# A change to a kernel

A Trainium2 kernel in Tile for eight cores. Each change is traced through the code before it is run; then its result is given, and at the end why.

## The inputs

From the reference program:

~~~python
D_MODEL = 1024
BATCH = 1
SEQ = 256
DEPTH = 1
PLE_DIM = 256
SGU_CHUNK = 128
SGU_GROUPS = 8
SGU_WIDTH = D_MODEL
SGU_GROUP_DIM = SGU_WIDTH // SGU_GROUPS
ATT_HEADS = 16
HEAD_DIM = 64
ATT_WIDTH = ATT_HEADS * HEAD_DIM
MOBA_BLOCK = 256
MOBA_TOPK = 3
Q_CHUNK = 64
REL_BUCKETS = 32
REL_MAX_DIST = 1024
D_FF = 4 * D_MODEL
EPS = 1e-6
SPLITS = (SGU_WIDTH, SGU_WIDTH, ATT_WIDTH, ATT_WIDTH, ATT_WIDTH, D_MODEL, D_MODEL)
IN_COLS = sum(SPLITS)
kernel_name = "hybrid_gmlp_moba_gated_block"
_gather_blocks = jax.vmap(jax.vmap(lambda blocks, idx: blocks[idx]))
_drawn_inputs = setup_float32
def setup_float32(seed: int = 0) -> dict:
    key = jax.random.key(0)
    ks = jax.random.split(key, 20)
    f32 = jnp.float32
    nrm = lambda k, shape, s: jax.random.normal(k, shape, f32) * s
    L = DEPTH
    return {
        "x": nrm(ks[0], (BATCH, SEQ, D_MODEL), 1.0),
        "p": nrm(ks[1], (DEPTH, BATCH, SEQ, PLE_DIM), 1.0),
        "norm_mix_g": 1.0 + nrm(ks[2], (L, D_MODEL), 0.05),
        "w_in": nrm(ks[3], (L, D_MODEL, IN_COLS), D_MODEL ** -0.5),
        "w_sgu_spatial": nrm(ks[4], (L, SGU_GROUPS, SGU_CHUNK, SGU_CHUNK), SGU_CHUNK ** -0.5),
        "b_sgu_spatial": 1.0 + nrm(ks[5], (L, SGU_GROUPS, SGU_CHUNK), 0.1),
        "ln_v_g": 1.0 + nrm(ks[6], (L, SGU_WIDTH), 0.05),
        "ln_v_b": nrm(ks[7], (L, SGU_WIDTH), 0.02),
        "rel_bias": nrm(ks[8], (REL_BUCKETS, ATT_HEADS), 0.5),
        "w_out": nrm(ks[9], (L, D_MODEL, D_MODEL), D_MODEL ** -0.5),
        "norm_ffn_g": 1.0 + nrm(ks[10], (L, D_MODEL), 0.05),
        "w_ff1": nrm(ks[11], (L, D_MODEL, D_FF), D_MODEL ** -0.5),
        "w_ff2": nrm(ks[12], (L, D_FF, D_MODEL), D_FF ** -0.5),
        "norm_ple_g": 1.0 + nrm(ks[13], (L, D_MODEL), 0.05),
        "w_ple_gate": nrm(ks[14], (L, D_MODEL, D_MODEL), D_MODEL ** -0.5),
        "w_ple_proj": nrm(ks[15], (L, PLE_DIM, D_MODEL), PLE_DIM ** -0.5),
        "norm_final_g": 1.0 + nrm(ks[16], (D_MODEL,), 0.05),
    }
def setup_float32(seed=0):
    import zlib
    import numpy as np
    out = dict(_drawn_inputs(seed))
    spreads = {}
    factors = {'ln_v_g': 4.606, 'ln_v_b': 8.0, 'norm_ple_g': 25.019}
    for name, (base, spread) in spreads.items():
        noise = np.random.default_rng([zlib.crc32(name.encode()), seed]).standard_normal(out[name].shape)
        drawn = base * np.exp(spread * noise) if base else spread * noise
        out[name] = __import__('jax').numpy.asarray(drawn.astype(out[name].dtype))
    for name, factor in factors.items():
        out[name] = (out[name] * factor).astype(out[name].dtype)
    return out
def setup_inputs():
    return {k: jnp.asarray(v).astype(jnp.bfloat16) for k, v in setup_float32(0).items()}
~~~

## The kernel

This version passes the check below.

~~~python
import numpy as np
import ml_dtypes
import concourse.bass as bass
from concourse import mybir
from concourse.replica_groups import get_hbm_peer
BF = mybir.dt.bfloat16
F32 = mybir.dt.float32
ALU = mybir.AluOpType
ACTF = mybir.ActivationFunctionType
AX = mybir.AxisListType
EngineType = mybir.EngineType
G = [list(range(8))]
EPS = 1e-6
NEG = -1e30
CORES = ("core_a", "core_b", "hbm")
def input_shard_spec():
    return {
        "w_sgu_spatial": (None, CORES, None, None),
        "b_sgu_spatial": (None, CORES, None),
        "ln_v_g": (None, CORES),
        "ln_v_b": (None, CORES),
        "rel_bias": (None, CORES),
        "w_out": (None, None, CORES),
        "norm_ffn_g": (None, CORES),
        "w_ff1": (None, None, CORES),
        "w_ff2": (None, CORES, None),
        "w_ple_proj": (None, None, CORES),
    }
def bucket_of(n):
    if n < 16:
        return n
    nf = np.float32(n)
    v = np.log(nf / np.float32(16)) / np.float32(np.log(64.0)) * np.float32(16)
    return min(16 + int(v), 31)
def consts():
    oh = np.zeros((33, 384), np.float32)
    for m in range(384):
        d = 255 - m
        oh[bucket_of(d) if d >= 0 else 32, m] = 1
    return oh
def kernel(tc, ins, outs):
    nc = tc.nc
    out = outs[0]
    oh_d = nc.inline_tensor(consts().astype(ml_dtypes.bfloat16), name="onehot_c")
    with (
        tc.sbuf_pool(name="sb", bufs=1) as sb,
        tc.psum_pool(name="pp", bufs=7) as pp,
        tc.manual_schedule(engines={EngineType.PE, EngineType.Activation, EngineType.DVE, EngineType.SP}),
    ):
        def ps(shape=(128, 512), dt=F32):
            return pp.tile(list(shape), dt, tag="ps", name="ps")
        def bcast(stream, out_ap, in_ap, **kw):
            with tc.collective(replica_groups=G, shared_outs=[out_ap], sems=1, stream=stream) as cc:
                (recv,) = cc.sems
                inc = cc.remote_dma_broadcast_einops(out_ap, in_ap, remote_sem=recv, **kw)
                cc.wait_inc(recv, inc, acquire=[out_ap])
        def swap(stream, outs2, in_ap):
            with tc.collective(replica_groups=G, shared_outs=[outs2], sems=1, stream=stream) as cc:
                (recv,) = cc.sems
                for arm in tc.SwitchCoreId([EngineType.Pool], n=128):
                    peer = get_hbm_peer(arm.pa)
                    for h in range(2):
                        pr = slice(64 * h, 64 * h + 64)
                        cc.remote_dma(outs2[pr, h, :], in_ap[pr, :], remote_sem=recv, pid=peer.peer_pid,
                                      routing_id=peer.peer_routing_id, dma_engine_mask=peer.peer_dma_mask)
                cc.wait_inc(recv, 32, acquire=[outs2])
        def after(dma, *insts):
            for i in insts:
                tc.add_manual_dep(dma.ins, i.ins.name,
                                  mybir.DependencyInfo(mybir.DependencyClass.Sync, mybir.DependencyReason.DATA),
                                  reason="queue order")
        xs = sb.tile([128, 2, 1024], BF, name="xs")
        ident = sb.tile([128, 128], BF, name="ident")
        vec = sb.tile([32, 128], BF, name="vec")
        tab = sb.tile([33, 2], BF, name="tab")
        oh = sb.tile([33, 384], BF, name="oh")
        jrev = sb.tile([128, 128], BF, name="jrev")
        sel = sb.tile([128, 2, 32], BF, name="sel")
        onesq = sb.tile([128, 128], BF, name="onesq")
        ws = sb.tile([128, 128], BF, name="ws")
        vec2 = sb.tile([32, 128], BF, name="vec2")
        bs = sb.tile([1, 128], BF, name="bs")
        lnb = sb.tile([1, 128], BF, name="lnb")
        grp = sb.tile([128, 128], F32, name="grp")
        pf = sb.tile([128, 2, 256], BF, name="pf")
        gf = sb.tile([128, 256], BF, name="gf")
        dum = sb.tile([128, 512], BF, name="dum")
        ones = sb.tile([1, 128], BF, name="ones")
        nc.vector.memset(vec[:], 0.0)
        nc.vector.memset(tab[32:33, :], NEG)
        nc.vector.memset(onesq[:], 1.0)
        nc.gpsimd.affine_select(ident[:], onesq[:], [[-1, 128]], ALU.is_equal, 0.0, base=0, channel_multiplier=1)
        nc.gpsimd.affine_select(jrev[:], onesq[:], [[1, 128]], ALU.is_equal, 0.0, base=-127, channel_multiplier=1)
        nc.vector.memset(dum[:], 0.0)
        nc.vector.memset(vec2[:], 0.0)
        nc.vector.memset(ones[:], 1.0)
        nc.vector.memset(sel[:], 0.0)
        qk = sb.tile([128, 2, 2, 256], BF, name="qk")
        nc.vector.memset(qk[:], 0.0)
        dps = pp.tile([128, 512], F32, tag="dm", name="dm", bufs=1)
        def warm(n):
            for _ in range(n):
                nc.tensor.matmul(dps[:], dum[:, 0:128], dum[:], start=True, stop=True)
        nh = sb.tile([128, 2], F32, name="nh")
        nc.vector.memset(nh[:], -0.5)
        epst = sb.tile([128, 1], F32, name="epst")
        nc.vector.memset(epst[:], EPS)
        onesf = sb.tile([128, 128], F32, name="onesf")
        nc.gpsimd.memset(onesf[:], 1.0)
        def rsq(name, o, ms, n):
            t = sb.tile([128, n], F32, name=name + "_m")
            nc.vector.tensor_scalar(t[:], ms, EPS, None, ALU.add)
            nc.gpsimd.tensor_tensor(o, t[:], nh[:, 0:n], ALU.pow)
        pid_pe = nc.tensor.partition_id()
        warm(3)
        x0 = ins["x"][0]
        nc.sync.dma_start(out=xs[:, 0, :], in_=x0[0:128, :])
        nc.scalar.dma_start(out=xs[:, 1, :], in_=x0[128:256, :])
        nc.scalar.dma_start(out=vec[0:8, :], in_=ins["norm_mix_g"][0].rearrange("(k p) -> k p", p=128))
        pid = nc.sync.partition_id()
        gl = sb.tile([1, 1], F32, name="gl")
        nc.scalar.activation(gl[:], ones[0:1, 0:1], ACTF.Gelu_apprx_tanh)
        ssq = sb.tile([128, 4], F32, name="ssq")
        junk = sb.tile([128, 1024], BF, name="junk")
        junk2 = sb.tile([128, 1024], BF, name="junk2")
        dg = sb.tile([128, 2, 128], BF, name="dg")
        rx = sb.tile([128, 2], F32, name="rx")
        rxm = sb.tile([128, 2], F32, name="rxm")
        def sumsq(b):
            nc.scalar.activation(junk[:, 0:512], xs[:, b, 0:512], ACTF.Square, scale=1.0 / 32,
                                 accum_out=ssq[:, 2 * b:2 * b + 1])
            nc.vector.scalar_tensor_tensor(junk2[:, 0:512], xs[:, b, 512:1024], 1.0 / 1024, xs[:, b, 512:1024],
                                           ALU.mult, ALU.mult, accum_out=ssq[:, 2 * b + 1:2 * b + 2])
        wsrc = ins["w_in"][0].rearrange("(k p) (s r c) -> s p k r c", p=128, s=7, r=8)
        w = {}
        names = ["u", "v", "q", "k", "va", "ga", "gb"]
        wd = {}
        wpair = ins["w_in"][0].rearrange("(k p) c -> p k c", p=128)
        for nm in ["v", "qk", "va", "u", "ga", "gb"]:
            if nm == "qk":
                w[nm] = sb.tile([128, 8, 256], BF, name="w_" + nm)
                src = wpair[:, :, bass.ds(pid * 128 + (pid & 1) * 896 + 2048, 256)]
            else:
                s = names.index(nm)
                w[nm] = sb.tile([128, 8, 128], BF, name="w_" + nm)
                src = wsrc[s, :, :, bass.ds(pid, 1), :].rearrange("p k r c -> p k (r c)")
            if nm == "u":
                wd[nm] = nc.sync.dma_start(out=w[nm][:, 0:4, :], in_=src[:, 0:4, :])
                for h in range(2):
                    us = u_sb[h:h + 1, :]
                    hank = bass.AP(tensor=us.tensor, offset=us.offset, ap=[list(us.ap[0]), [1, 128], [1, 256]])
                    nc.sync.dma_start(out=hk[:, h, :], in_=hank)
                du2 = nc.sync.dma_start(out=w[nm][:, 4:8, :], in_=src[:, 4:8, :])
            else:
                wd[nm] = nc.sync.dma_start(out=w[nm][:], in_=src)
            if nm == "v":
                nc.sync.dma_start(out=tab[0:32, :], in_=ins["rel_bias"][:, :])
                nc.sync.dma_start(out=oh[:], in_=oh_d[:, :])
            if nm == "qk":
                hk = sb.tile([128, 2, 256], BF, name="hk")
                u_sb = sb.tile([2, 384], BF, name="u_sb")
                tps = [ps((128, 1024), BF) for _ in range(4)]
                vt_ps = ps((128, 1024), BF)
                u_ps = ps()
                def tr(b):
                    for k in range(8):
                        c0 = (k % 2) * 256 + b * 128
                        nc.tensor.transpose(tps[k // 2][:, c0:c0 + 128], xs[:, b, k * 128:(k + 1) * 128], ident[:])
                vT = sb.tile([128, 32], F32, name="vT")
                hT = sb.tile([128, 8, 256], BF, name="hT")
                def ev_dve(q):
                    nc.vector.tensor_tensor(hT[:, 2 * q:2 * q + 2, :],
                                            tps[q][:, 0:512].rearrange("p (k t) -> p k t", k=2),
                                            vT[:, 2 * q:2 * q + 2].unsqueeze(2).to_broadcast((128, 2, 256)), ALU.mult)
                def ev_act(q):
                    for k in (2 * q, 2 * q + 1):
                        c0 = (k % 2) * 256
                        nc.scalar.activation(hT[:, k, :], tps[q][:, c0:c0 + 256], ACTF.Copy, scale=vT[:, k:k + 1])
                tr(0)
                nc.tensor.transpose(vt_ps[:, 0:32], vec[:], ident[0:32, 0:32])
                tr(1)
                nc.tensor.matmul(u_ps[0:2, 0:384], tab[:], oh[:], start=True, stop=True)
                sumsq(0)
                sumsq(1)
                sq2 = ssq[:].rearrange("p (b z) -> p z b", z=2)
                nc.vector.scalar_tensor_tensor(rxm[:], sq2[:, 0, :], EPS, sq2[:, 1, :], ALU.add, ALU.add)
                irx = nc.gpsimd.tensor_tensor(rx[:], rxm[:], nh[:], ALU.pow)
                for dst, src in ((vec2[0:8, :], ins["norm_ple_g"][0].rearrange("(k p) -> k p", p=128)),
                                 (vec2[8:9, :], ins["norm_ffn_g"][:, :]), (vec2[9:10, :], ins["ln_v_g"][:, :]),
                                 (bs[:], ins["b_sgu_spatial"][0]), (lnb[:], ins["ln_v_b"][:, :])):
                    after(nc.gpsimd.dma_start(out=dst, in_=src), irx)
                nc.vector.tensor_copy(vT[:], vt_ps[:, 0:32])
                ev_act(1)
                ev_dve(0)
                ev_dve(2)
                ev_act(3)
                nc.scalar.activation(u_sb[:], u_ps[0:2, 0:384], ACTF.Copy)
                for b in range(2):
                    nc.vector.tensor_scalar(dg[:, b, :], ident[:], rx[:, b:b + 1], None, ALU.mult)
            if nm == "va":
                nc.sync.dma_start(out=ws[:], in_=ins["w_sgu_spatial"][0, 0])
        after(wd["va"], wd["v"])
        after(wd["u"], wd["qk"])
        wo = sb.tile([128, 8, 128], BF, name="wo")
        wf1 = sb.tile([128, 8, 512], BF, name="wf1")
        wf2 = sb.tile([128, 4, 1024], BF, name="wf2")
        wg = sb.tile([128, 8, 1024], BF, name="wg")
        wp = sb.tile([128, 2, 128], BF, name="wp")
        dwo = nc.sync.dma_start(out=wo[:], in_=ins["w_out"][0].rearrange("(p k) n -> p k n", k=8))
        after(dwo, du2)
        nc.sync.dma_start(out=pf[:], in_=ins["p"][0, 0].rearrange("(b p) c -> p b c", p=128))
        f1src = ins["w_ff1"][0].rearrange("(k p) n -> p k n", p=128)
        df1 = [nc.sync.dma_start(out=wf1[:, k0:k1, c0:c0 + 256], in_=f1src[:, k0:k1, c0:c0 + 256])
               for (k0, k1, c0) in ((0, 4, 0), (4, 8, 0), (0, 4, 256))]
        f2src = ins["w_ff2"][0].rearrange("(k p) n -> p k n", p=128)
        df2 = [nc.sync.dma_start(out=wf2[:, 0, 0:512], in_=f2src[:, 0, 0:512])]
        dwp = nc.sync.dma_start(out=wp[:], in_=ins["w_ple_proj"][0].rearrange("(p k) n -> p k n", k=2))
        df1.append(nc.sync.dma_start(out=wf1[:, 4:8, 256:512], in_=f1src[:, 4:8, 256:512]))
        df2 += [nc.sync.dma_start(out=wf2[:, k, c0:c1], in_=f2src[:, k, c0:c1])
               for (k, c0, c1) in ((0, 512, 1024), (1, 0, 1024), (2, 0, 1024), (3, 0, 1024))]
        kord = (0, 2, 4, 6, 1, 3, 5, 7)
        dwg = [nc.sync.dma_start(out=wg[:, h:h + 1, :],
                                 in_=ins["w_ple_gate"][0, h * 128:(h + 1) * 128, :].rearrange("(k p) n -> p k n", p=128))
               for h in kord[0:6]]
        dwg += [nc.sync.dma_start(out=wg[:, h:h + 1, :],
                                  in_=ins["w_ple_gate"][0, h * 128:(h + 1) * 128, :].rearrange("(k p) n -> p k n", p=128))
                for h in kord[6:8]]
        dgf = nc.sync.dma_start(
            out=gf[:],
            in_=ins["norm_final_g"].rearrange("(j c) -> j c", j=4).unsqueeze(1).to_broadcast((4, 32, 256)))
        after(df1[0], wd["ga"])
        def projT(nm, h):
            t = ps()
            for k in range(8):
                nc.tensor.matmul(t[:, 0:256], w[nm][:, k, :], h[:, k, :], start=(k == 0), stop=(k == 7))
            return t
        def projN(nm, h):
            t = ps()
            for b in range(2):
                for k in range(8):
                    nc.tensor.matmul(t[:, b * 128:(b + 1) * 128], h[:, k, b * 128:(b + 1) * 128], w[nm][:, k, :],
                                     start=(k == 0), stop=(k == 7))
            return t
        v_ps = [ps() for _ in range(2)]
        rb_ps = ps()
        vord = (2, 0, 1, 3, 6, 4, 5, 7)
        for k in vord:
            for b in range(2):
                nc.tensor.matmul(v_ps[b][:, 0:128], hT[:, k, b * 128:(b + 1) * 128], w["v"][:, k, :],
                                 start=(k == vord[0]), stop=(k == vord[-1]))
        nc.tensor.matmul(rb_ps[:, 0:256], onesq[:], dg[:].rearrange("p b c -> p (b c)"), start=True, stop=True)
        rb = sb.tile([128, 256], BF, name="rb")
        nc.vector.tensor_copy(rb[:], rb_ps[:, 0:256])
        h2 = sb.tile([128, 8, 256], BF, name="h2")
        def norm_h(q):
            return nc.vector.tensor_tensor(h2[:, 2 * q:2 * q + 2, :], hT[:, 2 * q:2 * q + 2, :],
                                    rb[:].unsqueeze(1).to_broadcast((128, 2, 256)), ALU.mult)
        def projH(half, h):
            t = ps()
            for k in range(8):
                nc.tensor.matmul(t[:, 0:256], w["qk"][:, k, bass.ds(half * 128, 128)], h[:, k, :],
                                 start=(k == 0), stop=(k == 7))
            return t
        par = pid_pe & 1
        snd = sb.tile([128, 256], BF, name="snd")
        t_ps = projH(1 - par, hT)
        norm_h(0)
        ih = norm_h(1)
        norm_h(2)
        isnd = nc.vector.scalar_tensor_tensor(snd[:], t_ps[:, 0:256], 0.125 ** 0.5, rb[:], ALU.mult, ALU.mult)
        swap("qk", qk[:, 1, :, :], snd[:])
        norm_h(3)
        after(du2, ih)
        after(wd["ga"], isnd)
        o_ps = projH(par, h2)
        nc.vector.tensor_scalar(qk[0:64, 0, 0, :], o_ps[0:64, 0:256],
                                0.125 ** 0.5, None, ALU.mult)
        vg = sb.tile([128, 2, 128], F32, name="vg")
        for b in range(2):
            nc.scalar.activation(vg[:, b, :], v_ps[b][:, 0:128], ACTF.Gelu_apprx_tanh, scale=rx[:, b:b + 1])
        ex = sb.tile([1, 1], F32, name="ex")
        nc.scalar.activation(ex[:], vg[0:1, 0, 0:1], ACTF.Exp)
        nc.scalar.activation(qk[64:128, 0, 1, :], o_ps[64:128, 0:256], ACTF.Copy, scale=0.125 ** 0.5)
        wsm = sb.tile([128, 128], BF, name="wsm")
        nc.gpsimd.affine_select(wsm[:], ws[:], [[-1, 128]], ALU.is_ge, 0.0, base=0, channel_multiplier=1)
        st = sb.tile([128, 2, 6], F32, name="st")
        for b in range(2):
            ist = nc.vector.bn_stats(st[:, b, :], vg[:, b, :])
        after(wd["gb"], ist)
        sta = sb.tile([128, 8, 12], F32, name="sta")
        bcast("e0", sta[:], st[:].rearrange("p b c -> p (b c)"), repeat="R p f -> S p R f")
        mx = sb.tile([128, 4], F32, name="mx")
        e = sb.tile([128, 2, 384], BF, name="e")
        den = sb.tile([128, 4], F32, name="den")
        rden = sb.tile([128, 4], F32, name="rden")
        pn = [sb.tile([128, 2, (i + 1) * 128], BF, name=f"pn{i}") for i in range(2)]
        cols = [(0, 128), (128, 384)]
        va_ps = projN("va", h2)
        va = sb.tile([128, 2, 128], BF, name="va")
        nc.scalar.activation(va[:].rearrange("p b c -> p (b c)"), va_ps[:, 0:256], ACTF.Copy, scale=0.5)
        s_pss = [ps() for _ in range(2)]
        def scores(i):
            c0, c1 = cols[i]
            n = c1 - c0
            s_ps = s_pss[i]
            for h in range(2):
                nc.tensor.matmul(s_ps[:, h * n:(h + 1) * n],
                                 qk[:, bass.ds(par, 1), h, i * 128:(i + 1) * 128].rearrange("p o t -> p (o t)"),
                                 qk[:, bass.ds(1 - par, 1), h, 0:n].rearrange("p o t -> p (o t)"),
                                 start=(h == 0), stop=False, skip_group_check=True)
            for h in range(2):
                nc.tensor.matmul(s_ps[:, h * n:(h + 1) * n], jrev[:], hk[:, h, 256 - n:256], start=False, stop=(h == 1),
                                 skip_group_check=True)
            nc.vector.tensor_reduce(mx[:, 2 * i:2 * i + 2], s_ps[:, 0:2 * n].rearrange("p (h n) -> p h n", h=2),
                                    AX.X, ALU.max, negate=True)
        def exps(i, h):
                c0, c1 = cols[i]
                n = c1 - c0
                s_ps = s_pss[i]
                nc.scalar.activation(e[:, h, c0:c1], s_ps[:, h * n:(h + 1) * n], ACTF.Exp,
                                     bias=mx[:, 2 * i + h:2 * i + h + 1], accum_out=den[:, 2 * i + h:2 * i + h + 1])
        scores(0)
        scores(1)
        wt_ps = ps((128, 1024), BF)
        nc.tensor.transpose(wt_ps[:, 0:128], wsm[:], ident[:])
        u_ps2 = projT("u", h2)
        exps(0, 0)
        exps(0, 1)
        exps(1, 0)
        usq = sb.tile([128, 256], F32, name="usq")
        nc.scalar.activation(usq[:], u_ps2[:, 0:256], ACTF.Square)
        exps(1, 1)
        wsT = sb.tile([128, 128], BF, name="wsT")
        nc.vector.tensor_copy(wsT[:], wt_ps[:, 0:128])
        vT2 = sb.tile([128, 32], F32, name="vT2")
        g3h = sb.tile([128, 8], F32, name="g3h")
        mv = sb.tile([128, 2, 2], F32, name="mv")
        for b in range(2):
            nc.vector.bn_aggr(mv[:, b, :], sta[:, :, b * 6:(b + 1) * 6])
        rv = sb.tile([128, 2], F32, name="rv")
        rsq("rv", rv[:], mv[:, :, 1], 2)
        def norm_p(i):
            c0, c1 = cols[i]
            nc.vector.reciprocal(rden[:, 2 * i:2 * i + 2], den[:, 2 * i:2 * i + 2])
            for h in range(2):
                nc.vector.tensor_scalar(pn[i][:, h, :], e[:, h, c0:c1], rden[:, 2 * i + h:2 * i + h + 1], None, ALU.mult)
        norm_p(0)
        uz = sb.tile([128, 256], F32, name="uz")
        nc.vector.scalar_tensor_tensor(uz[:], usq[:], 1.0 / 0.044715, u_ps2[:, 0:256], ALU.add, ALU.mult)
        vh = sb.tile([128, 2, 128], BF, name="vh")
        for b, eng in ((1, nc.gpsimd), (0, nc.vector)):
            eng.tensor_scalar(vh[:, b, :], vg[:, b, :], mv[:, b, 0:1], rv[:, b:b + 1], ALU.subtract, ALU.mult)
        norm_p(1)
        p2_ps = ps()
        nc.tensor.matmul(p2_ps[0:1, 128:256], onesq[:, 0:1], wsT[:], start=True, stop=True)
        rs = sb.tile([1, 128], BF, name="rs")
        nc.scalar.activation(rs[:], p2_ps[0:1, 128:256], ACTF.Copy)
        vt2_ps = ps((128, 1024), BF)
        nc.tensor.transpose(vt2_ps[:, 0:32], vec2[:], ident[0:32, 0:32])
        nc.scalar.activation(vT2[:], vt2_ps[:, 0:32], ACTF.Copy)
        pT = [sb.tile([128, 2, (i + 1) * 128], BF, name=f"pT{i}") for i in range(2)]
        pT_ps = []
        def trP(i):
            t = ps((128, 1024), BF)
            for h in range(2):
                for z in range(i + 1):
                    c0 = (h * (i + 1) + z) * 128
                    nc.tensor.transpose(t[:, c0:c0 + 128], pn[i][:, h, z * 128:(z + 1) * 128], ident[:])
            pT_ps.append(t)
        def evP(i):
            nc.scalar.activation(pT[i][:].rearrange("p h c -> p (h c)"), pT_ps[i][:, 0:256 * (i + 1)], ACTF.Copy)
        ga_ps = ps()
        for k in range(8):
            if k == 4:
                trP(0)
            nc.tensor.matmul(ga_ps[:, 0:256], w["ga"][:, k, :], h2[:, k, :], start=(k == 0), stop=(k == 7))
        m_ps = ps()
        nc.tensor.matmul(m_ps[:, 256:384], lnb[:], rs[:], start=True, stop=False)
        nc.tensor.matmul(m_ps[:, 256:384], ones[:], bs[:], start=False, stop=True)
        for b in range(2):
            nc.tensor.matmul(m_ps[:, b * 128:(b + 1) * 128], vh[:, b, :], wsT[:], start=True, stop=True)
        uth = sb.tile([128, 256], F32, name="uth")
        ta = sb.tile([128, 256], F32, name="ta")
        evP(0)
        nc.scalar.activation(uth[:], uz[:], ACTF.Tanh, scale=0.7978845608028654 * 0.044715)
        nc.scalar.activation(ta[:], ga_ps[:, 0:256], ACTF.Tanh, scale=0.5)
        p2 = sb.tile([128, 128], F32, name="p2")
        nc.scalar.activation(p2[:], m_ps[:, 256:384], ACTF.Copy)
        ug = sb.tile([128, 256], F32, name="ug")
        nc.vector.scalar_tensor_tensor(ug[:], uth[:], 1.0, u_ps2[:, 0:256], ALU.add, ALU.mult)
        mm = sb.tile([128, 2, 128], F32, name="mm")
        tgu = sb.tile([128, 256], F32, name="tgu")
        aa = sb.tile([128, 256], F32, name="aa")
        tb = sb.tile([128, 2, 128], F32, name="tb")
        bbm = sb.tile([128, 2, 128], F32, name="bbm")
        mg = [sb.tile([128, 128], BF, name=f"mg{b}") for b in range(2)]
        img = []
        def f_y(b, y_ps):
            for h in range(2):
                yo = y_ps[64 * h:64 * h + 64, 0:128]
                for z in range(b + 1):
                    nc.tensor.matmul(yo, va[:, z, 64 * h:64 * h + 64], pT[b][:, h, z * 128:(z + 1) * 128],
                                     start=(z == 0), stop=(z == b))
        def f_mm(b):
            nc.vector.scalar_tensor_tensor(mm[:, b, :], m_ps[:, b * 128:b * 128 + 128], vT2[:, 9:10], p2[:],
                                           ALU.mult, ALU.add)
        def f_tgu(b):
            bc = slice(b * 128, b * 128 + 128)
            nc.vector.scalar_tensor_tensor(tgu[:, bc], ta[:, bc], 1.0, ug[:, bc], ALU.add, ALU.mult)
        for b in range(2):
            bc = slice(b * 128, b * 128 + 128)
            gb_ps = ps()
            y_ps = ps()
            if b == 0:
                f_y(0, y_ps)
            for k in range(8):
                nc.tensor.matmul(gb_ps[:, 0:128], w["gb"][:, k, :], h2[:, k, bc], start=(k == 0), stop=(k == 7))
            if b == 0:
                trP(1)
            else:
                f_y(1, y_ps)
            if b == 0:
                f_tgu(0)
                f_mm(0)
                f_tgu(1)
            iaa = nc.vector.scalar_tensor_tensor(aa[:, bc], mm[:, b, :], 0.25, tgu[:, bc], ALU.mult, ALU.mult)
            nc.scalar.activation(tb[:, b, :], gb_ps[:, 0:128], ACTF.Tanh, scale=0.5)
            if b == 0:
                evP(1)
            nc.vector.scalar_tensor_tensor(bbm[:, b, :], tb[:, b, :], 1.0, y_ps[:, 0:128], ALU.add, ALU.mult)
            img.append(nc.vector.tensor_tensor(mg[b][:], bbm[:, b, :], aa[:, bc], ALU.add))
            if b == 0:
                f_mm(1)
        after(dwp, img[0])
        after(df1[3], iaa)
        mga = [sb.tile([128, 8, 128], BF, name=f"mga{b}") for b in range(2)]
        for b in range(2):
            bcast(f"e1_{b}", mga[b][:], mg[b][:], repeat="R (a b) f -> S (R a) b f", sizes={"b": 8})
        x1_ps = [ps() for _ in range(2)]
        for b in range(2):
            nc.tensor.matmul(x1_ps[b][:, 0:128], xs[:, b, bass.ds(pid_pe * 128, 128)], ident[:], start=True, stop=False)
        pt_ps = ps((128, 1024), BF)
        for kk in range(2):
            for b in range(2):
                nc.tensor.transpose(pt_ps[:, (2 * kk + b) * 128:(2 * kk + b + 1) * 128],
                                    pf[:, b, :].rearrange("p (c k) -> p k c", k=2)[:, kk, :], ident[:])
        pT2 = sb.tile([128, 2, 256], BF, name="pT2")
        nc.vector.tensor_copy(pT2[:].rearrange("p a b -> p (a b)"), pt_ps[:, 0:512])
        warm(3)
        xr = sb.tile([128, 8, 2, 2, 16], BF, name="xr")
        xg = [sb.tile([128, 128], BF, name=f"xg{b}") for b in range(2)]
        xga = [sb.tile([128, 8, 128], BF, name=f"xga{b}") for b in range(2)]
        ixg = []
        for b in range(2):
            for k in range(8):
                nc.tensor.matmul(x1_ps[b][:, 0:128], wo[:, k, :], mga[b][:, k, :], start=False, stop=(k == 7))
            ixg.append(nc.vector.tensor_scalar(xg[b][:], x1_ps[b][:, 0:128], vT2[:, 8:9], None, ALU.mult))
            nc.scalar.activation(xr[:, :, 0, b, :], x1_ps[b][:, 0:128].rearrange("p (a s) -> p s a", s=8), ACTF.Copy)
            bcast(f"e2_{b}", xga[b][:], xg[b][:], repeat="R p f -> S p R f")
        nc.vector.tensor_scalar(g3h[:], vT2[:, 0:8], 0.5, None, ALU.mult)
        g16 = sb.tile([128, 16], F32, name="g16")
        nc.vector.tensor_reduce(g16[:], ident[:].rearrange("p (r c) -> p c r", c=16), AX.X, ALU.add)
        for b in range(2):
            nc.vector.tensor_copy(sel[:, b, 16 * b:16 * b + 16], g16[:])
        g32 = sb.tile([128, 32], F32, name="g32")
        nc.vector.tensor_reduce(g32[:], ident[:].rearrange("p (r c) -> p c r", c=32), AX.X, ALU.add)
        nc.vector.tensor_scalar(grp[:].rearrange("p (r c) -> p r c", c=32), g32[:].unsqueeze(1).to_broadcast((128, 4, 32)),
                                1.0 / 1024, None, ALU.mult)
        pj_ps = ps()
        for kk in range(2):
            nc.tensor.matmul(pj_ps[:, 0:256], wp[:, kk, :], pT2[:, kk, :], start=(kk == 0), stop=(kk == 1))
        nc.scalar.activation(xr[:, :, 1, :, :].rearrange("p s b a -> p s (b a)"),
                             pj_ps[:, 0:256].rearrange("p (a s) -> p s a", s=8), ACTF.Copy, scale=0.5)
        after(df2[1], ixg[0])
        after(df2[2], ixg[1])
        chain = [*df2[2:], *dwg]
        for d, e in zip(chain[4:9], (chain[0], chain[1], chain[2], chain[3], chain[4])):
            after(d, e)
        xra = sb.tile([128, 8, 64], BF, name="xra")
        bcast("e2b", xra[:], xr[:].rearrange("p s z b a -> p s (z b a)"), rearrange="R P S F -> S P R F")
        warm(3)
        act = sb.tile([128, 4, 2, 128], BF, name="act")
        for b in range(2):
            for g in range(2):
                f = ps()
                for i in range(2):
                    m = 2 * g + i
                    for k in range(8):
                        nc.tensor.matmul(f[:, i * 128:(i + 1) * 128], wf1[:, k, m * 128:(m + 1) * 128], xga[b][:, k, :],
                                         start=(k == 0), stop=(k == 7))
                if (b, g) == (1, 1):
                    sqx = sb.tile([128, 8, 32], BF, name="sqx")
                    nc.vector.tensor_tensor(sqx[:], xra[:, :, 0:32], xra[:, :, 0:32], ALU.mult)
                r = sb.tile([128, 256], F32, name=f"r{b}{g}")
                nc.scalar.activation(r[:], f[:, 0:256], ACTF.Relu)
                nc.vector.tensor_tensor(act[:, 2 * g:2 * g + 2, b, :], r[:].rearrange("p (m t) -> p m t", m=2),
                                        f[:, 0:256].rearrange("p (m t) -> p m t", m=2), ALU.mult)
        r3 = []
        for b in range(2):
            f2 = sb.tile([128, 4, 256], BF, name=f"f2_{b}")
            rr = sb.tile([128, 4, 256], BF, name=f"r3_{b}")
            r3.append(rr)
            for n in range(4):
                f = ps()
                for m in range(4):
                    nc.tensor.matmul(f[:, 0:256], act[:, m, b, :], wf2[:, m, n * 256:(n + 1) * 256],
                                     start=(m == 0), stop=(m == 3))
                if (b, n) == (0, 0):
                    bc_ps = ps()
                    for k in range(8):
                        nc.tensor.matmul(bc_ps[:, 0:32], onesq[:], sqx[:, k, :], start=(k == 0), stop=(k == 7))
                if n % 2 == 0:
                    i2 = nc.vector.tensor_copy(f2[:, n, :], f[:, 0:256])
                    if (b, n) == (1, 2):
                        after(dwg[6], i2)
                else:
                    nc.scalar.activation(f2[:, n, :], f[:, 0:256], ACTF.Copy)
                if b == 0 and n % 2 == 1 or b == 1 and n > 0:
                    h = slice(n, n + 1) if b == 1 and n > 1 else slice(n - 1, n + 1)
                    bcast(f"e3_{b}{n}", rr[:, h, :], f2[:, h, :], rearrange="R (a S) c d -> S (R a) c d")
                if (b, n) == (0, 0):
                    trow = sb.tile([128, 2, 32], F32, name="trow")
                    nc.vector.tensor_scalar(trow[:, 0, :], bc_ps[:, 0:32], 1.0 / 1024, EPS, ALU.mult, ALU.add)
                    nc.vector.reciprocal(trow[:, 1, :], trow[:, 0, :])
                    x1d = sb.tile([128, 8, 32], BF, name="x1d")
                    nc.vector.tensor_tensor(x1d[:], xra[:, :, 0:32],
                                            trow[:, 0, :].unsqueeze(1).to_broadcast((128, 8, 32)), ALU.mult)
                if (b, n) == (0, 2):
                    r1 = sb.tile([128, 1], F32, name="r1")
                    r1j = sb.tile([128, 32], F32, name="r1j")
                    nc.vector.scalar_tensor_tensor(r1j[:], trow[:, 1, :], 1.0, g32[:], ALU.mult, ALU.mult,
                                                   accum_out=r1[:])
                    rg = sb.tile([128, 8, 32], F32, name="rg")
                    nc.vector.tensor_tensor(rg[:], g3h[:].unsqueeze(2).to_broadcast((128, 8, 32)),
                                            trow[:, 1, :].unsqueeze(1).to_broadcast((128, 8, 32)), ALU.mult)
        fT_ps = ps()
        ff_ps = ps()
        def red_t(b, k):
            nc.tensor.matmul(fT_ps[:, k * 32:(k + 1) * 32], r3[b][:, k // 2, (k % 2) * 128:(k % 2) * 128 + 128],
                             sel[:, b, :], start=(b == 0 and k == 0), stop=False, skip_group_check=True)
        def red_n(b, j):
            nc.tensor.matmul(ff_ps[32 * j:32 * j + 32, 0:256], sel[:, b, :], r3[b][:, j, :],
                             start=(b == 0), stop=(b == 1), skip_group_check=True)
        def regroup(t, src, c, only):
            for R in range(8):
                j = R // 2
                c0 = (R % 2) * 128
                nc.tensor.matmul(t[32 * j:32 * j + 32, c0:c0 + 128], src[:, R, c:c + 32], ident[:],
                                 start=only, stop=only, skip_group_check=True)
        for k in range(8):
            red_t(0, k)
        for j in range(4):
            red_n(0, j)
        nc.tensor.matmul(fT_ps[:, 0:256], ident[:], x1d[:].rearrange("p k t -> p (k t)"), start=False, stop=False,
                         skip_group_check=True)
        regroup(ff_ps, x1d, 0, False)
        for k in range(8):
            red_t(1, k)
        for j in range(4):
            red_n(1, j)
        pjr_ps = ps()
        regroup(pjr_ps, xra, 32, True)
        x2T = sb.tile([128, 8, 32], BF, name="x2T")
        nc.vector.tensor_tensor(x2T[:].rearrange("p k t -> p (k t)"), fT_ps[:, 0:256],
                                rg[:].rearrange("p k t -> p (k t)"), ALU.mult)
        x2b = sb.tile([128, 256], BF, name="x2b")
        s2 = sb.tile([128, 1], F32, name="s2")
        nc.scalar.activation(junk2[:, 0:256], ff_ps[:, 0:256], ACTF.Square, scale=r1, accum_out=s2[:])
        pj = sb.tile([128, 256], BF, name="pj")
        nc.scalar.activation(pj[:], pjr_ps[:, 0:256], ACTF.Copy)
        nc.scalar.activation(x2b[:], ff_ps[:, 0:256], ACTF.Copy, scale=r1)
        g_ps = ps()
        for i, k in enumerate(kord):
            if i == 2:
                sp2 = ps()
                nc.tensor.matmul(sp2[:, 0:1], grp[:], s2[:], start=True, stop=True)
            for j in range(4):
                nc.tensor.matmul(g_ps[32 * j:32 * j + 32, 0:256], x2T[:, k, :],
                                 wg[:, k, j * 256:(j + 1) * 256], start=(k == 0), stop=(k == 7), skip_group_check=True)
        rs3 = sb.tile([128, 1], F32, name="rs3")
        rsq("rs3", rs3[:], sp2[:, 0:1], 1)
        px = sb.tile([128, 256], BF, name="px")
        nc.vector.tensor_tensor(px[:], x2b[:], pj[:], ALU.add)
        tg = sb.tile([128, 256], BF, name="tg")
        nc.scalar.activation(tg[:], g_ps[:, 0:256], ACTF.Tanh, scale=rs3[:])
        nc.scalar.preload_act_table_set("natural_log_exp_and_others")
        gp = sb.tile([128, 256], BF, name="gp")
        nc.vector.tensor_tensor(gp[:], tg[:], pj[:], ALU.mult)
        x3 = sb.tile([128, 256], BF, name="x3")
        nc.vector.tensor_tensor(x3[:], gp[:], px[:], ALU.add)
        s3 = sb.tile([128, 1], F32, name="s3")
        nc.vector.scalar_tensor_tensor(junk[:, 0:256], x3[:], 1.0, x3[:], ALU.mult, ALU.mult, accum_out=s3[:])
        x3g = sb.tile([128, 256], F32, name="x3g")
        nc.vector.tensor_tensor(x3g[:], x3[:], gf[:], ALU.mult)
        sp3 = ps()
        nc.tensor.matmul(sp3[:, 0:1], grp[:], s3[:], start=True, stop=True)
        ln3 = sb.tile([128, 1], F32, name="ln3")
        nc.scalar.activation(ln3[:], sp3[:, 0:1], ACTF.Ln, bias=epst[:])
        rs4 = sb.tile([128, 1], F32, name="rs4")
        nc.scalar.activation(rs4[:], ln3[:], ACTF.Exp, scale=-0.5)
        o = sb.tile([128, 256], BF, name="o")
        nc.vector.tensor_scalar(o[:], x3g[:], rs4[:], None, ALU.mult)
        oa = sb.tile([128, 8, 256], BF, name="oa")
        for j in range(4):
            sl = slice(32 * j, 32 * j + 32)
            bcast(f"e4_{j}", oa[sl, :, :], o[sl, :], repeat="R p f -> S p R f")
            (nc.sync, nc.scalar, nc.sync, nc.gpsimd)[j].dma_start(
                out=out[0][:, j * 256:(j + 1) * 256].rearrange("(t r) c -> t r c", r=8), in_=oa[sl, :, :])
~~~

## The check

Each version is built for the chip and then run in the instruction-level simulator with its race detector on. The run must end, and the outputs must be finite and agree with the reference within bounds. A version can fail by a data race, a semaphore race, a deadlock, NaN or inf, wrong values, a read of memory that it has not written, or a refusal by the build. The simulator fills memory that was never written with NaN and refuses most reads of bytes that still belong to an earlier tile. Tile gives a tile its slot at its first write; tiles of one tag take their slots in the order in which the code first writes them, while other ready work may be reordered; a deadlock over slots is found when the kernel is built.

## Change 1, to the kernel above

~~~diff
--- before.py
+++ after.py
@@ -79,8 +79,8 @@
         onesq = sb.tile([128, 128], BF, name="onesq")
         ws = sb.tile([128, 128], BF, name="ws")
         vec2 = sb.tile([32, 128], BF, name="vec2")
-        bs = sb.tile([1, 128], BF, name="bs")
-        lnb = sb.tile([1, 128], BF, name="lnb")
+        rsb = sb.tile([2, 128], BF, name="rsb")
+        lb1 = sb.tile([2, 128], BF, name="lb1")
         grp = sb.tile([128, 128], F32, name="grp")
         pf = sb.tile([128, 2, 256], BF, name="pf")
         gf = sb.tile([128, 256], BF, name="gf")
@@ -93,6 +93,7 @@
         nc.gpsimd.affine_select(jrev[:], onesq[:], [[1, 128]], ALU.is_equal, 0.0, base=-127, channel_multiplier=1)
         nc.vector.memset(dum[:], 0.0)
         nc.vector.memset(vec2[:], 0.0)
+        nc.vector.memset(lb1[:], 1.0)
         nc.vector.memset(ones[:], 1.0)
         nc.vector.memset(sel[:], 0.0)
         qk = sb.tile([128, 2, 2, 256], BF, name="qk")
@@ -187,7 +188,7 @@
                 irx = nc.gpsimd.tensor_tensor(rx[:], rxm[:], nh[:], ALU.pow)
                 for dst, src in ((vec2[0:8, :], ins["norm_ple_g"][0].rearrange("(k p) -> k p", p=128)),
                                  (vec2[8:9, :], ins["norm_ffn_g"][:, :]), (vec2[9:10, :], ins["ln_v_g"][:, :]),
-                                 (bs[:], ins["b_sgu_spatial"][0]), (lnb[:], ins["ln_v_b"][:, :])):
+                                 (rsb[1:2, :], ins["b_sgu_spatial"][0]), (lb1[0:1, :], ins["ln_v_b"][:, :])):
                     after(nc.gpsimd.dma_start(out=dst, in_=src), irx)
                 nc.vector.tensor_copy(vT[:], vt_ps[:, 0:32])
                 ev_act(1)
@@ -353,8 +354,7 @@
         norm_p(1)
         p2_ps = ps()
         nc.tensor.matmul(p2_ps[0:1, 128:256], onesq[:, 0:1], wsT[:], start=True, stop=True)
-        rs = sb.tile([1, 128], BF, name="rs")
-        nc.scalar.activation(rs[:], p2_ps[0:1, 128:256], ACTF.Copy)
+        nc.scalar.activation(rsb[0:1, :], p2_ps[0:1, 128:256], ACTF.Copy)
         vt2_ps = ps((128, 1024), BF)
         nc.tensor.transpose(vt2_ps[:, 0:32], vec2[:], ident[0:32, 0:32])
         nc.scalar.activation(vT2[:], vt2_ps[:, 0:32], ACTF.Copy)
@@ -369,25 +369,29 @@
             pT_ps.append(t)
         def evP(i):
             nc.scalar.activation(pT[i][:].rearrange("p h c -> p (h c)"), pT_ps[i][:, 0:256 * (i + 1)], ACTF.Copy)
-        ga_ps = ps()
-        for k in range(8):
-            if k == 4:
-                trP(0)
-            nc.tensor.matmul(ga_ps[:, 0:256], w["ga"][:, k, :], h2[:, k, :], start=(k == 0), stop=(k == 7))
+        def gates(nm, b, ks=range(8), t=None):
+            t = ps() if t is None else t
+            for k in ks:
+                nc.tensor.matmul(t[:, 0:128], w[nm][:, k, :], h2[:, k, b * 128:(b + 1) * 128], start=(k == 0), stop=(k == 7))
+            return t
+        ga_ps = [gates("ga", 0)]
+        trP(0)
         m_ps = ps()
-        nc.tensor.matmul(m_ps[:, 256:384], lnb[:], rs[:], start=True, stop=False)
-        nc.tensor.matmul(m_ps[:, 256:384], ones[:], bs[:], start=False, stop=True)
-        for b in range(2):
-            nc.tensor.matmul(m_ps[:, b * 128:(b + 1) * 128], vh[:, b, :], wsT[:], start=True, stop=True)
+        nc.tensor.matmul(m_ps[:, 256:384], lb1[:], rsb[:], start=True, stop=True)
+        gb_ps = [gates("gb", 0)]
         uth = sb.tile([128, 256], F32, name="uth")
         ta = sb.tile([128, 256], F32, name="ta")
         evP(0)
         nc.scalar.activation(uth[:], uz[:], ACTF.Tanh, scale=0.7978845608028654 * 0.044715)
-        nc.scalar.activation(ta[:], ga_ps[:, 0:256], ACTF.Tanh, scale=0.5)
         p2 = sb.tile([128, 128], F32, name="p2")
         nc.scalar.activation(p2[:], m_ps[:, 256:384], ACTF.Copy)
+        nc.scalar.activation(ta[:, 0:128], ga_ps[0][:, 0:128], ACTF.Tanh, scale=0.5)
         ug = sb.tile([128, 256], F32, name="ug")
-        nc.vector.scalar_tensor_tensor(ug[:], uth[:], 1.0, u_ps2[:, 0:256], ALU.add, ALU.mult)
+        def f_ug(b):
+            bc = slice(b * 128, b * 128 + 128)
+            nc.vector.scalar_tensor_tensor(ug[:, bc], uth[:, bc], 1.0, u_ps2[:, bc], ALU.add, ALU.mult)
+        def m_mix(b):
+            nc.tensor.matmul(m_ps[:, b * 128:(b + 1) * 128], vh[:, b, :], wsT[:], start=True, stop=True)
         mm = sb.tile([128, 2, 128], F32, name="mm")
         tgu = sb.tile([128, 256], F32, name="tgu")
         aa = sb.tile([128, 256], F32, name="aa")
@@ -407,31 +411,40 @@
         def f_tgu(b):
             bc = slice(b * 128, b * 128 + 128)
             nc.vector.scalar_tensor_tensor(tgu[:, bc], ta[:, bc], 1.0, ug[:, bc], ALU.add, ALU.mult)
-        for b in range(2):
+        def f_tb(b):
+            nc.scalar.activation(tb[:, b, :], gb_ps[b][:, 0:128], ACTF.Tanh, scale=0.5)
+        def f_aa(b):
             bc = slice(b * 128, b * 128 + 128)
-            gb_ps = ps()
-            y_ps = ps()
-            if b == 0:
-                f_y(0, y_ps)
-            for k in range(8):
-                nc.tensor.matmul(gb_ps[:, 0:128], w["gb"][:, k, :], h2[:, k, bc], start=(k == 0), stop=(k == 7))
-            if b == 0:
-                trP(1)
-            else:
-                f_y(1, y_ps)
-            if b == 0:
-                f_tgu(0)
-                f_mm(0)
-                f_tgu(1)
-            iaa = nc.vector.scalar_tensor_tensor(aa[:, bc], mm[:, b, :], 0.25, tgu[:, bc], ALU.mult, ALU.mult)
-            nc.scalar.activation(tb[:, b, :], gb_ps[:, 0:128], ACTF.Tanh, scale=0.5)
-            if b == 0:
-                evP(1)
-            nc.vector.scalar_tensor_tensor(bbm[:, b, :], tb[:, b, :], 1.0, y_ps[:, 0:128], ALU.add, ALU.mult)
-            img.append(nc.vector.tensor_tensor(mg[b][:], bbm[:, b, :], aa[:, bc], ALU.add))
-            if b == 0:
-                f_mm(1)
-        after(dwp, img[0])
+            return nc.vector.scalar_tensor_tensor(aa[:, bc], mm[:, b, :], 0.25, tgu[:, bc], ALU.mult, ALU.mult)
+        def f_bbm(b):
+            nc.vector.scalar_tensor_tensor(bbm[:, b, :], tb[:, b, :], 1.0, y_ps[b][:, 0:128], ALU.add, ALU.mult)
+        def f_mg(b):
+            img.append(nc.vector.tensor_tensor(mg[b][:], bbm[:, b, :], aa[:, b * 128:b * 128 + 128], ALU.add))
+        y_ps = [ps() for _ in range(2)]
+        m_mix(0)
+        f_y(0, y_ps[0])
+        f_tb(0)
+        f_ug(0)
+        f_tgu(0)
+        f_mm(0)
+        f_ug(1)
+        f_aa(0)
+        f_bbm(0)
+        ga_ps.append(gates("ga", 1))
+        trP(1)
+        m_mix(1)
+        gb_ps.append(gates("gb", 1))
+        f_y(1, y_ps[1])
+        nc.scalar.activation(ta[:, 128:256], ga_ps[1][:, 0:128], ACTF.Tanh, scale=0.5)
+        evP(1)
+        f_mg(0)
+        f_mm(1)
+        f_tgu(1)
+        iaa = f_aa(1)
+        f_tb(1)
+        f_bbm(1)
+        f_mg(1)
+        after(df2[0], img[0])
         after(df1[3], iaa)
         mga = [sb.tile([128, 8, 128], BF, name=f"mga{b}") for b in range(2)]
         for b in range(2):
~~~

### Trace

1. The diff, hunk by hunk.
 - Tiles: `bs`, `lnb` [1,128] become `rsb`, `lb1` [2,128] in BF.
 - A DVE memset of `lb1` to 1.0 is added.
 - Two Pool-queue DMAs now target `rsb[1:2, :]` and `lb1[0:1, :]`.
 - `rs` goes; the Act copy of `p2_ps[0:1, 128:256]` writes `rsb[0:1, :]`.
 - The `ga` projection is split into two 128-column `gates` tiles, `gb` 0 moves forward, and the two K=1 bias matmuls become one K=2 matmul. `ug` splits into halves, and the mixing matmuls become `m_mix(b)`.
 - The loop over b is unrolled by hand; tag "ps" (7 buffers) gains one tile.
 - `after(dwp, img[0])` becomes `after(df2[0], img[0])`.

2. Is the merged bias the same value? The matmul is lhsT.T @ rhs with `lb1` stationary and `rsb` moving. Output [p,t] = lb1[0,p]·rsb[0,t] + lb1[1,p]·rsb[1,t]. Row 0 of `lb1` is ln_v_b, row 1 stays 1.0, `rsb` row 0 holds the row sums and row 1 holds b_sgu. That gives lnb[p]·rs[t] + bs[t], which is what the two K=1 matmuls summed. With `start=True, stop=True` the group is complete in one instruction.

3. Are all four rows written, and in the right order? `memset(lb1[:], 1.0)` covers both rows and is traced before the DMA to `lb1[0:1, :]`, so the overwrite of row 0 is a tracked write after write. `rsb` row 1 comes from the DMA after `irx`; row 0 comes from the Act copy. These are disjoint partitions, and the matmul follows both. A DMA may start at partition 1. The engine writes start at partition 0. Sources are [1,128] per core after sharding, matching both destinations. No use of `bs`, `lnb` or `rs` remains; `ones` is still read by the `gl` activation. Closed.

4. PSUM flags in `m_ps`. Columns 256:384 are written first; `p2` reads them before `m_mix(0)` is traced. `m_mix(0)` with start clears the written-bits of the bank, but the Trainium skill's PSUM page says only the bits are cleared and data stays. `f_mm(0)` reads 0:128 before `m_mix(1)` writes 128:256, and `f_mm(1)` comes after it. Every group has closed before the next starts, so no partial sum is lost.

5. Could Act reading `m_ps` for `p2`, or DVE in `f_mm(0)`, collide with PE in the same bank? Tile serialises accesses of two engines to one bank of a tensor: `m_mix(0)` waits for the `p2` copy, and `m_mix(1)` waits for `f_mm(0)`. The K=2 matmul and the K=128 `m_mix(0)` use different row extents of the array in one bank. The `p2` read lies between them and orders them through a semaphore. Closed.

6. Slots, taken pessimistically as a ring of seven by first write on PE. Number s0=0, s1=1, wt=2, u_ps2=3, p2_ps=4, vt2=5, ga0=6, pT0=7, m=8, gb0=9, y0=10, ga1=11, pT1=12, gb1=13, y1=14, x1_0=15, x1_1=16, pt=17.
 - pT0 needs s0 (exps(0,·)), m needs s1 (exps(1,1)), gb0 needs wt (the `wsT` copy): all precede on their engines.
 - y0 needs `u_ps2`, whose last read is `f_ug(1)`. This is the tight one. DVE runs f_ug(0), f_tgu(0), f_mm(0), f_ug(1). `f_mm(0)` needs `m_mix(0)`, which PE issues before `f_y(0)`. `f_tgu(0)` needs `ta[:, 0:128]`, which Act computes from ga0 and which comes before `f_tb(0)`. `f_ug(1)` can therefore finish without y0.
 - ga1 needs p2_ps, pT1 needs vt2, gb1 needs ga0, y1 needs pT0: all have earlier readers.
 - x1_0 needs m, read last by `f_mm(1)`. Before it DVE has `f_bbm(0)` and `f_mg(0)`, needing y0 and gb0; `m_mix(1)` is already issued on PE. No cycle.
 - x1_1 needs gb0 (`f_tb(0)`), pt needs y0, the following `pj_ps` needs ga1, then the FFN tiles need pT1, gb1 and y1. All readers are in the gate block, which waits for nothing later. A free-pool allocator asks for less. Closed.

7. Does the in-order Act stream deadlock against PE? Act: evP(0), uth, p2, ta half 0, f_tb(0), ta half 1, evP(1), f_tb(1). PE: ga0, trP(0), bias, gb0, m_mix(0), f_y(0), ga1, trP(1), m_mix(1), gb1, f_y(1). `f_y(0)` waits for evP(0), which needs trP(0) only. Half 1 of `ta` needs ga1, behind `f_y(0)`, which is satisfied. `f_y(1)` waits for evP(1), which needs trP(1), earlier on PE. f_tb(1) needs gb1. No back edge.

8. The DVE stream: f_ug(0), f_tgu(0), f_mm(0), f_ug(1), f_aa(0), f_bbm(0), f_mg(0), f_mm(1), f_tgu(1), f_aa(1), f_bbm(1), f_mg(1). `aa` half 0 needs mm0 and tgu0, both earlier. `f_tgu(1)` reads ug half 1 (written by f_ug(1)) and ta half 1. `f_mg(0)` reads bbm0 and aa0. `f_aa(1)` reads mm1 and tgu1. All intermediates are written before being read, and each half uses its own columns. Each operation has at most one PSUM tensor input (`u_ps2`, `m_ps` or `y_ps`), so the skill's warning about a second PSUM input does not apply.

9. Column indices. `gates` uses `h2[:, k, b*128:(b+1)*128]` into `t[:, 0:128]`; `ta` half 1 reads `ga_ps[1][:, 0:128]`. Inside `f_y` the parameter `y_ps` is one tile, while `f_bbm` indexes the list, and calls pass `y_ps[0]` and `y_ps[1]`. `img` gets exactly two entries, and `mg[b]` is as before. Values agree.

10. Is the moved DMA wait a cycle? SP order: dwo, pf, df1[0..2], df2[0], dwp, df1[3], df2[1..]. `df2[0]` now waits for `f_mg(0)`, and everything behind it on SP waits too. `f_mg(0)` needs w["ga"], w["gb"], ws and the others ahead in the queue; it needs neither `wp`, `wf2`, nor the tail of `wf1`. `df1[3]` waits for `iaa` = `f_aa(1)`, later on DVE and likewise independent. `pf`, read by the `pt_ps` transposes, is ahead of `df2[0]`. dwp loses its own wait but writes a tile nobody wrote before. w["gb"] waits for `ist`, long before its earlier use in `gates("gb", 0)`. No cycle.

11. Space: two small tiles replace three of the same padded width, so SBUF does not grow. No added semaphores or streams: broadcasts e1_0 and e1_1 are untouched, still following mg0 and mg1.

12. Weighing: the riskiest new access is the first write of y0 under slot pressure from `u_ps2`; it closes because `m_mix(0)` stands before `f_y(0, y_ps[0])`, freeing `f_ug(1)` to complete. Next is the K=2 bias, closed by the memset and the Act copy filling the remaining rows. Nothing found fails; a pass is forecast.

Verdict before the run: it passes the check (chance of passing: 90 in 100).

### Result

The version read memory that it had not written, or went out of bounds.

~~~text
concourse.bass_interp.WorkerFailure: Worker process crashed during simulation: 1 (exit code 1), 2 (exit code 1), 3 (exit code 1), 5 (exit code 1), 6 (exit code 1), 7 (exit code 1), 8 (exit code 1)
Worker 1 raised RuntimeError: Attempt to read data for sbuf tensor pT1_658 (id: 74) accessed memory that's uninitialized
(The other workers' errors are in this exception's `raised`, and on stderr.)
~~~

## Trying a fix

The message, from worker 1, names SBUF tensor `pT1_658`: the tile `pT[1]`, named by `name=f"pT{i}"`. Its only writer is `evP(1)`, its only reader `f_y(1, y_ps[1])`. Change 1 unrolled the loop by hand and put `f_y(1, y_ps[1])` before `evP(1)`; the loop had called `evP(1)` in round 0 and `f_y(1, y_ps)` in round 1. Tile takes dependencies from program order, so the matmuls got no wait on the copy, and the copy instead waits for them to finish reading. The matmuls read bytes never written. The repair must put the write first in the code. Moving `f_y(1, y_ps[1])` behind `evP(1)` crosses Act lines only, so the order on PE and on Act stays. The other calls of the unrolled block each have their writers ahead.

~~~diff
--- before.py
+++ after.py
@@ -435,7 +435,7 @@
         m_mix(1)
         gb_ps.append(gates("gb", 1))
-        f_y(1, y_ps[1])
         nc.scalar.activation(ta[:, 128:256], ga_ps[1][:, 0:128], ACTF.Tanh, scale=0.5)
         evP(1)
+        f_y(1, y_ps[1])
         f_mg(0)
         f_mm(1)
~~~

`f_y(1, y_ps[1])` now waits for `evP(1)`, which needs only `trP(1)` and earlier Act work, all ahead of it on PE, so no cycle appears. First writes of the "ps" tiles keep their order, and no tile or semaphore count is added. The remaining risk is a fault hidden behind the first, in the later gate block or in the moved wait of `df2[0]`; the recount finds none. Chance of passing: 92 in 100.

The patched version passed the check.

The pass confirms that tracing the read of `pT[1]` after its write cures the fault, in the simulator only, since the patched version was not run on a chip. The added wait is the one that the data needs, and no part of the change is given up. Another place to mend would be to move `evP(1)` up, anywhere between `trP(1)` and `f_y(1, y_ps[1])`. The pass shows no second fault behind the first.

## Why change 1 failed

The rule that decides is Tile's: it builds its dependencies from accesses in the order in which the code issues them, so a read traced before the first write gets no edge to it. The unchanged loop protected these lines by making the write one round earlier.

A chip would be harmed too (not run): the matmuls would consume whatever bytes SBUF held there, since the code orders the write after the read.

The trace in hindsight. Step 7 went wrong. It states "`f_y(1)` waits for evP(1), which needs trP(1), earlier on PE", assuming that the wait exists because the data needs it. Its own lists keep Act and PE apart, so they do not show which of the two calls is printed first. Its companion line, that `f_y(0)` waits for `evP(0)`, is right, since `evP(0)` is printed earlier.

Step 8's "All intermediates are written before being read" holds for the DVE operands that it walks; it does not cover `pT[1]`, read by PE and written by Act.

Step 11 holds on the count of tiles: three [1,128] tiles (`bs`, `lnb`, `rs`) became two (`rsb`, `lb1`). Step 5's ordering of the K=2 matmul and `m_mix(0)` through the `p2` read stands.

Listing each `f_y` call beside its `evP` in source order would have shown the fault before the run.

To carry over. When a loop is unrolled by hand in Tile, check for every tile, whether it passes between engines or stays on one, that each read is printed after the write whose bytes it needs, because a read traced first never waits for the later write.
